# A change to a kernel

A Trainium2 kernel in Tile for eight cores. Each change is traced through the code before it is run; then its result is given, and at the end why.

## The inputs

From the reference program:

~~~python
D_MODEL = 2048
BATCH = 1
SEQ = 256
DEPTH = 1
CHUNK = 64
N_MEM = 256
NORM_EPS = 1e-6
NEG_INF = -1e30
A_HEADS = 8
A_HEAD_DIM = 128
A_WIDTH = A_HEADS * A_HEAD_DIM
A_LEFT_CHUNKS = 8
A_BAND = (A_LEFT_CHUNKS + 1) * CHUNK
REL_CLIP = 128
B_HEADS = 16
B_HEAD_DIM = 64
B_WIDTH = B_HEADS * B_HEAD_DIM
DECAY_LORA = 64
ICLR_LORA = 64
GN_EPS = 64e-5
C_HEADS = 4
C_HEAD_DIM = 256
C_WIDTH = C_HEADS * C_HEAD_DIM
IN_SPLITS = (A_WIDTH,) * 4 + (B_WIDTH,) * 4 + (DECAY_LORA, ICLR_LORA) + (C_WIDTH,) * 2 + (D_MODEL,) * 3
IN_COLS = sum(IN_SPLITS)
kernel_name = "hybrid_chunkattn_rwkv7_memxattn"
_drawn_inputs = setup_float32
def setup_float32(seed: int = 0) -> dict:
    key = jax.random.key(0)
    ks = jax.random.split(key, 32)
    nrm = lambda k, shape, sc: jax.random.normal(k, shape, jnp.float32) * sc
    L = DEPTH
    return {
        "x": nrm(ks[0], (BATCH, SEQ, D_MODEL), 1.0),
        "mem": nrm(ks[1], (BATCH, N_MEM, D_MODEL), 1.0),
        "norm_g": 1.0 + nrm(ks[2], (L, D_MODEL), 0.1),
        "w_in": nrm(ks[3], (L, D_MODEL, IN_COLS), D_MODEL ** -0.5),
        "a_q_g": 1.0 + nrm(ks[4], (L, A_HEAD_DIM), 0.1),
        "a_k_g": 1.0 + nrm(ks[5], (L, A_HEAD_DIM), 0.1),
        "a_rel_bias": nrm(ks[6], (L, A_HEADS, 2 * REL_CLIP + 1), 0.5),
        "w_up_a": nrm(ks[7], (L, A_WIDTH, D_MODEL), A_WIDTH ** -0.5),
        "b_mu_rkv": jax.random.uniform(ks[8], (L, 3, B_WIDTH), jnp.float32),
        "b_mu_w": jax.random.uniform(ks[9], (L, DECAY_LORA), jnp.float32),
        "b_mu_a": jax.random.uniform(ks[10], (L, ICLR_LORA), jnp.float32),
        "b_w0": jax.random.uniform(ks[11], (L, B_WIDTH), jnp.float32, minval=-3.0, maxval=0.5),
        "b_w2": nrm(ks[12], (L, DECAY_LORA, B_WIDTH), 0.1),
        "b_a0": nrm(ks[13], (L, B_WIDTH), 0.5),
        "b_a2": nrm(ks[14], (L, ICLR_LORA, B_WIDTH), 0.1),
        "b_k_k": 0.85 + nrm(ks[15], (L, B_WIDTH), 0.05),
        "b_k_a": 1.0 + nrm(ks[16], (L, B_WIDTH), 0.05),
        "b_r_k": nrm(ks[17], (L, B_HEADS, B_HEAD_DIM), 0.1),
        "b_ln_w": 1.0 + nrm(ks[18], (L, B_WIDTH), 0.1),
        "b_ln_b": nrm(ks[19], (L, B_WIDTH), 0.02),
        "w_up_b": nrm(ks[20], (L, B_WIDTH, D_MODEL), B_WIDTH ** -0.5),
        "mem_norm_g": 1.0 + nrm(ks[21], (L, D_MODEL), 0.1),
        "w_mem_kv": nrm(ks[22], (L, D_MODEL, 2 * C_WIDTH), D_MODEL ** -0.5),
        "c_q_g": 1.0 + nrm(ks[23], (L, C_HEAD_DIM), 0.1),
        "c_k_g": 1.0 + nrm(ks[24], (L, C_HEAD_DIM), 0.1),
        "w_up_c": nrm(ks[25], (L, C_WIDTH, D_MODEL), C_WIDTH ** -0.5),
        "w_o": nrm(ks[26], (L, D_MODEL, D_MODEL), D_MODEL ** -0.5),
    }
def setup_float32(seed=0):
    import zlib
    import numpy as np
    out = dict(_drawn_inputs(seed))
    spreads = {}
    factors = {'a_q_g': 8.0,
     'a_k_g': 8.0,
     'a_rel_bias': 9.303,
     'b_mu_w': 64.0,
     'b_k_k': 64.0,
     'b_k_a': 14.661,
     'b_ln_b': 24.432,
     'mem_norm_g': 8.0,
     'c_q_g': 8.0,
     'c_k_g': 8.0,
     'b_w2': 5.724,
     'b_ln_w': 4.943}
    for name, (base, spread) in spreads.items():
        noise = np.random.default_rng([zlib.crc32(name.encode()), seed]).standard_normal(out[name].shape)
        drawn = base * np.exp(spread * noise) if base else spread * noise
        out[name] = jnp.asarray(drawn.astype(out[name].dtype))
    for name, factor in factors.items():
        out[name] = (out[name] * factor).astype(out[name].dtype)
    return out
def setup_inputs():
    return {k: jnp.asarray(v).astype(jnp.bfloat16) for k, v in setup_float32(0).items()}
~~~

## The kernel

This version passes the check below. Parts that the changes do not touch are left out, as marked.

~~~python
# ... lines 1 to 8 stand in the diff
ALU = mybir.AluOpType
AF = mybir.ActivationFunctionType
X = mybir.AxisListType.X
C8 = ("core_a", "core_b", "hbm")
GROUPS = [list(range(8))]
def input_shard_spec():
    return {
# ... lines 16 to 19 left out
        "w_o": (None, None, C8),
        "b_mu_rkv": (None, None, C8),
        "b_w0": (None, C8),
        "b_a0": (None, C8),
        "b_w2": (None, None, C8),
        "b_a2": (None, None, C8),
        "b_k_k": (None, C8),
        "b_k_a": (None, C8),
        "b_r_k": (None, C8, None),
        "b_ln_w": (None, C8),
        "b_ln_b": (None, C8),
    }
def _consts():
    p = np.arange(128)[:, None]
    f = np.arange(128)[None, :]
    same = lambda b: (p // b) == (f // b)
    up, lo = p < f, p > f
    mats = [
# ... lines 38 to 40 left out
        up & same(16),
        lo & same(16),
    ]
    for b in (16, 32, 64):
        ring = same(2 * b) & ~same(b)
        mats += [up & ring, lo & ring]
# ... lines 47 to 52 stand in the diff
    pid = nc.partition_id()
    par = nc.snap(pid % 2, min_val=0, max_val=1)
    hd = nc.snap(pid // 2, min_val=0, max_val=3)
    bfc_np, u8_np, eye_np = _consts()
    bfc_d = nc.inline_tensor(bfc_np, name="c_bf")
    u8_d = nc.inline_tensor(u8_np, name="c_u8")
# ... lines 59 to 113 stand in the diff
        ld = {}
# ... lines 115 to 161 stand in the diff
        V.memset(oneb[:], 1.0)
        mhalf = st([128, 4], F32, "mhalf")
# ... lines 164 to 181 stand in the diff
            S.activation(jv[:, 0:2048], src[:, 0, :], AF.Square, accum_out=ss[:, 0:1])
            V.scalar_tensor_tensor(jv[:, 2048:4096], src[:, 1, :], 1.0, src[:, 1, :], ALU.mult, ALU.mult, accum_out=ss[:, 1:2])
            V.tensor_scalar(ss[:], ss[:], 1.0 / 2048, 1e-6, ALU.mult, ALU.add)
            rstd = st([128, 2], F32, nm + "rstd")
            rsqrt(rstd[:], ss[:])
            rstd2 = st([128, 2], F32, nm + "rstd2")
            V.tensor_tensor(rstd2[:], rstd[:], rstd[:], ALU.mult)
            for kt in range(16):
                p = pt.tile([128, 256], BF, name="trp", tag="tr")
                for t in range(2):
                    T.transpose(p[:, t * 128:(t + 1) * 128], src[:, t, kt * 128:(kt + 1) * 128], ident)
                if kt % 2:
                    V.tensor_scalar(hT[:, kt, :], p[:], col(gkey, kt), None, ALU.mult)
# ... lines 195 to 206 stand in the diff
                T.matmul(p[:, :] if out is None else p, lhsT=ld[w][:, kt, c0:c0 + 128], rhs=rhs_t[:, kt, :], start=(kt == 0), stop=(kt == 15))
            return p
        def shifted(w, muc, nm):
            p = proj(w, hT)
# ... lines 211 to 217 stand in the diff
            return o
        wdad = shifted("wda", col("muwa"), "wdad")
        td = st([128, 256], BF, "td")
        S.activation(td[0:64, :], wdad[0:64, :], AF.Tanh)
        S.copy(td[64:128, :], wdad[64:128, :])
        tw = st([128, 256], F32, "tw")
        ta = st([128, 256], F32, "ta")
        pw = ps.tile([128, 2, 256], F32, name="pw", tag="sm")
        for i in range(2):
            T.matmul(pw[:, i, :], lhsT=w2p[:, i, :], rhs=td[:], start=True, stop=True)
        S.activation(tw[:], pw[:, 0, :], AF.Tanh, bias=w0h, scale=0.5)
        S.activation(ta[:], pw[:, 1, :], AF.Tanh, bias=a0h, scale=0.5)
        lw = st([128, 256], F32, "lw")
        ce = float(-0.5 * np.exp(-0.5))
        V.tensor_scalar(lw[:], tw[:], ce, ce, ALU.mult, ALU.add)
# ... lines 233 to 237 left out
        for c in range(2):
            V.tensor_tensor_scan(cx[:, c, 1:129], ones[:], lw[:, c * 128:(c + 1) * 128], 0.0, ALU.mult, ALU.add)
            V.tensor_scalar(nmid[:, c:c + 1], cx[:, c, 64:65], -1.0, None, ALU.mult)
            S.activation(Ex[:, c, :], cx[:, c, :], AF.Exp, bias=nmid[:, c:c + 1])
            S.activation(Em[:, c, :], cx[:, c, 1:129], AF.Exp, bias=cx[:, c, 64:65], scale=-1.0)
        kf = shifted("wk", col("mu", 1), "kf")
        sqk = st([128, 256], BF, "sqk")
# ... lines 245 to 253 left out
        rexp = st([128, 2, 2, 64], F32, "rexp")
# ... lines 255 to 257 left out
        kkn = st([128, 256], F32, "kkn")
        V.scalar_tensor_tensor(kkn[:], kf[:], col("b_k_k"), pkn[:], ALU.mult, ALU.mult)
# ... lines 260 to 264 left out
        AR = st([128, 2, 2, 2, 128], BF, "AR")
        G.memset(AR[:], 0)
# ... lines 267 to 269 left out
        for h in range(2):
            r_ = slice(64 * h, 64 * h + 64)
            V.scalar_tensor_tensor(AR[r_, :, h, 0, :], c3(kkn)[r_], -1.0, Ex[r_, :, 0:128], ALU.mult, ALU.mult)
        bt = wk.tile([128, 256], F32, name="bt", tag="bt", bufs=1)
        V.scalar_tensor_tensor(bt[:], ta[:], 1.0, kkn[:], ALU.add, ALU.mult)
        V.scalar_tensor_tensor(BT[:], c3(bt), 0.5, Em[:], ALU.mult, ALU.mult)
        rf = shifted("wr", col("mu", 0), "rf")
        for h in range(2):
            r_ = slice(64 * h, 64 * h + 64)
            V.tensor_tensor(AR[r_, :, h, 1, :], c3(rf)[r_], Ex[r_, :, 1:129], ALU.mult)
# ... lines 280 to 282 left out
        for c in range(2):
            G.memset(NB[c][:], 0)
            G.memset(KB[c][:], 0)
            G.memset(LL[c][:], 0)
# ... lines 287 to 300 stand in the diff
            return cb[:, i:i + 1, :].to_broadcast([128, 2, 128])
        TT_ = [None, None]
        for c in range(2):
            N = NB[c][:, :, 0, :]
            L = LL[c]
            wt = lambda nm, k=2: wk.tile([128, k, 2, 128], BF, name=nm + str(c), tag=nm + str(c), bufs=2)
# ... lines 307 to 310 left out
            for l in range(3):
                G.tensor_tensor(Cm[:, l, 0], N, mb(5 + 2 * l), ALU.mult)
                G.tensor_tensor(Cm[:, l, 1], L[:], mb(6 + 2 * l), ALU.mult)
            P = wt("P")
# ... lines 315 to 327 stand in the diff
                P2 = wt("P")
                V.tensor_tensor(P2[:], P[:], q[:], ALU.add)
# ... lines 330 to 343 stand in the diff
                        T.matmul(q[:, 1, h, :], lhsT=P[:, 0, h, :], rhs=Y[:, 1, h, :], start=True, stop=True)
                P2 = wt("P")
# ... lines 346 to 356 stand in the diff
        rk2 = st([128, 256], BF, "rk2")
# ... lines 358 to 374 stand in the diff
        V.scalar_tensor_tensor(zt[:], cx[:, 0, 128:129], nmid[:, 0:1], cx[:, 1, 64:65], ALU.add, ALU.add)
        S.activation(zfac[:], zt[:], AF.Exp)
        Zs = st([128, 128], BF, "Zs")
        for c in range(2):
            px = ps.tile([128, 128], F32, name="px", tag="sm")
            for h in range(2):
                hs = slice(64 * h, 64 * h + 64)
                T.matmul(px[:, hs], lhsT=KB[c][:, h, 0, :], rhs=tk[:, c, hs], start=True, stop=(c == 0))
                if c:
                    T.matmul(px[:, hs], lhsT=AR[:, c, h, 0, :], rhs=Zs[:, hs], start=False, stop=True)
            xb = st([128, 128], BF, f"xb{c}")
            S.copy(xb[:], px[:])
            pu = ps.tile([128, 128], F32, name="pu", tag="sm")
            for h in range(2):
                hs = slice(64 * h, 64 * h + 64)
                T.matmul(pu[:, hs], lhsT=TT_[c][:, 0, h, :], rhs=xb[:, hs], start=True, stop=True)
            ub = st([128, 128], BF, f"ub{c}")
            S.copy(ub[:], pu[:])
            if c == 0:
                pz = ps.tile([128, 128], F32, name="pz", tag="sm")
                T.matmul(pz[:], lhsT=tk[:, 2, :], rhs=tk[:, 0, :], start=True, stop=False)
                T.matmul(pz[:], lhsT=tk[:, 3, :], rhs=ub[:], start=False, stop=True)
                S.mul(Zs[:], pz[:], zfac[:])
            po = ps.tile([128, 128], F32, name="po", tag="sm")
            for h in range(2):
                hs = slice(64 * h, 64 * h + 64)
                T.matmul(po[:, hs], lhsT=KB[c][:, h, 1, :], rhs=tk[:, c, hs], start=True, stop=False)
                if c:
                    T.matmul(po[:, hs], lhsT=AR[:, c, h, 1, :], rhs=Zs[:, hs], start=False, stop=False)
# ... lines 404 to 410 left out
            V.tensor_scalar(ve[:], bag[:, :, 1], 64e-5, None, ALU.add)
            gr = st([128, 2], F32, f"gr{c}")
            rsqrt(gr[:], ve[:])
            on = st([128, 128], BF, f"on{c}")
# ... lines 415 to 556 stand in the diff
            for d in range(2):
                proj("g" + n, hT, d * 128, out=pg[:, d, :])
            gz = wk.tile([128, 2, 256], F32, name="gz", tag="gz", bufs=1)
# ... lines 560 to 597 stand in the diff
~~~

## The check

Each version is built for the chip and then run in the instruction-level simulator with its race detector on. The run must end, and the outputs must be finite and agree with the reference within bounds. A version can fail by a data race, a semaphore race, a deadlock, NaN or inf, wrong values, a read of memory that it has not written, or a refusal by the build. The simulator fills memory that was never written with NaN and refuses most reads of bytes that still belong to an earlier tile. Tile gives a tile its slot at its first write; tiles of one tag take their slots in the order in which the code first writes them, while other ready work may be reordered; a deadlock over slots is found when the kernel is built.

## Change 1, to the kernel above

~~~diff
--- before.py
+++ after.py
@@ -1,8 +1,9 @@
+from contextlib import ExitStack
 import numpy as np
 import ml_dtypes
 import concourse.bass as bass
 from concourse import mybir
-from concourse.kernels.custom_comms.mesh import tile_mesh_allgather_device
+from concourse.libnrt import PhysicalAddress, get_dma_mask_from_physical, logical_to_physical_core_id
 BF = mybir.dt.bfloat16
 F32 = mybir.dt.float32
 U8 = mybir.dt.uint8
@@ -47,6 +48,23 @@
     bfc = np.concatenate([m.astype(np.float32) for m in mats], 1).astype(ml_dtypes.bfloat16)
     u8 = np.concatenate([up, p <= f, up, p <= f, lo, lo], 1).astype(np.uint8)
     return bfc, u8, np.eye(128, dtype=np.float32)
+def _targets(arm):
+    first = arm.logical - arm.logical % 8
+    taken, res = 0, []
+    for rank in range(8):
+        phys = logical_to_physical_core_id(first + rank, arm.node_id_4, trn_type="TRN2")
+        free = get_dma_mask_from_physical(int(arm) % 128, phys) & ~taken
+        res.append([rank, phys, free])
+    res.sort(key=lambda t: bin(t[2]).count("1"))
+    out = []
+    for rank, phys, free in res:
+        free &= ~taken
+        mine = [e for e in range(16) if free >> e & 1][:2]
+        assert len(mine) == 2
+        mask = sum(1 << e for e in mine)
+        taken |= mask
+        out.append((rank, PhysicalAddress.from_phys(phys, node_id=arm.node_id_4), mask))
+    return out
 def kernel(tc, ins, outs):
     nc = tc.nc
     V, S, G, T, SY = nc.vector, nc.scalar, nc.gpsimd, nc.tensor, nc.sync
@@ -59,55 +77,78 @@
     eye_d = nc.inline_tensor(eye_np, name="c_eye")
     rel_d = nc.dram_tensor("rel_ext", [512], BF)
     with tc.sbuf_pool(name="sb", bufs=1) as sb, tc.sbuf_pool(name="wk", bufs=2) as wk, \
-            tc.psum_pool(name="pm", bufs=4) as pm, tc.psum_pool(name="pt", bufs=2) as pt, \
-            tc.psum_pool(name="ps", bufs=2) as ps:
+            tc.psum_pool(name="pm", bufs=2) as pm, tc.psum_pool(name="pt", bufs=2) as pt, \
+            tc.psum_pool(name="ps", bufs=1) as ps, ExitStack() as stack:
         def st(shape, dt, name, tag=None):
             return sb.tile(shape, dt, name=name, tag=tag or name)
-        def bank(shape, dt=F32):
-            return pm.tile(shape, dt, name="mm", tag="mm")
+        def bank(shape, dt=F32, tag="mm"):
+            return pm.tile(shape, dt, name=tag, tag=tag)
+        full = {n: st([128, 8, 256], BF, "full" + n) for n in "acb"}
+        mfull = [st([128, 8, 2, 128], BF, f"mfull{t}") for t in range(2)]
+        ofull = [st([128, 8, 256], BF, f"ofull{t}") for t in range(2)]
+        shared = [*full.values(), *mfull, *ofull]
+        cc = stack.enter_context(tc.collective(replica_groups=GROUPS, shared_outs=[t[:] for t in shared], sems=7))
+        def send(jobs):
+            for arm in tc.SwitchCoreId([mybir.EngineType.Pool]):
+                me = arm.logical % 8
+                tg = _targets(arm)
+                for k, dst, src in jobs:
+                    cc.remote_dma_fused([
+                        bass.RemoteDMATransfer(
+                            dma_engine_mask=mask, srcs=[src],
+                            dsts=[bass.Dst(dst[:, me, :], rid=pa.rid, pnc=pa.pnc, write_sem=cc.sems[k].sem)])
+                        for _, pa, mask in tg])
+            for k, dst, src in jobs:
+                cc.wait_inc(cc.sems[k], 16, acquire=[dst])
         xt = st([128, 2, 2048], BF, "xt")
         mt_ = st([128, 2, 2048], BF, "mt")
         xv = ins["x"][0].rearrange("(t p) d -> p t d", p=128)
         mv = ins["mem"][0].rearrange("(t p) d -> p t d", p=128)
         for t in range(2):
             SY.dma_start(out=xt[:, t, :], in_=xv[:, t, :])
+        ident_t = st([128, 128], BF, "ident")
+        S.dma_start(out=ident_t[:], in_=bfc_d[:, 0:128])
+        ident = ident_t[:]
+        rowg = {}
+        rmap = {}
+        def rowgroup(g, n):
+            rowg[g] = [st([n, 128], BF, "rows" + g), 0]
+            V.memset(rowg[g][0][:], 0)
+        def addrow(g, key, ap2d, eng=G, c0=0, adv=True):
+            t, row = rowg[g]
+            n = ap2d.shape[0]
+            eng.dma_start(out=t[row:row + n, c0:c0 + ap2d.shape[1]], in_=ap2d)
+            if key:
+                rmap[key] = (g, row)
+            if adv:
+                rowg[g][1] += n
+        rowgroup("a", 16)
+        addrow("a", "ng", ins["norm_g"][0].rearrange("(n f) -> n f", f=128), S)
+        eye = st([128, 128], F32, "eye")
+        S.dma_start(out=eye[:], in_=eye_d[:, :])
         cb = st([128, 11, 128], BF, "cb")
         S.dma_start(out=cb[:], in_=bfc_d[:, :].rearrange("p (n f) -> p n f", f=128))
-        rows = st([64, 128], BF, "rows")
-        V.memset(rows[:], 0)
-        rmap = {}
-        nrow = 0
-        eng = [S, G]
-        ne = 0
-        def addrow(key, ap2d):
-            nonlocal nrow, ne
-            n = ap2d.shape[0]
-            eng[ne % 2].dma_start(out=rows[nrow:nrow + n, 0:ap2d.shape[1]], in_=ap2d)
-            ne += 1
-            rmap[key] = nrow
-            nrow += n
-        addrow("ng", ins["norm_g"][0].rearrange("(n f) -> n f", f=128))
-        addrow("mg", ins["mem_norm_g"][0].rearrange("(n f) -> n f", f=128))
-        addrow("mu", ins["b_mu_rkv"][0])
-        G.dma_start(out=rows[nrow:nrow + 1, 0:64], in_=ins["b_mu_w"][:, :])
-        S.dma_start(out=rows[nrow:nrow + 1, 64:128], in_=ins["b_mu_a"][:, :])
-        rmap["muwa"] = nrow
-        nrow += 1
-        for k in ("b_w0", "b_a0", "b_k_k", "b_k_a"):
-            addrow(k, ins[k][:, :])
-        addrow("b_r_k", ins["b_r_k"][:, :, :].rearrange("o h d -> o (h d)"))
-        for k in ("b_ln_w", "b_ln_b", "a_q_g", "a_k_g"):
-            addrow(k, ins[k][:, :])
-        addrow("cq", ins["c_q_g"][0].rearrange("(n f) -> n f", f=128))
-        addrow("ck", ins["c_k_g"][0].rearrange("(n f) -> n f", f=128))
-        eye = st([128, 128], F32, "eye")
-        G.dma_start(out=eye[:], in_=eye_d[:, :])
         mk8 = st([128, 6, 128], U8, "mk8")
-        G.dma_start(out=mk8[:], in_=u8_d[:, :].rearrange("p (n f) -> p n f", f=128))
+        S.dma_start(out=mk8[:], in_=u8_d[:, :].rearrange("p (n f) -> p n f", f=128))
+        rowgroup("b", 16)
+        addrow("b", None, ins["b_mu_w"][:, :], adv=False)
+        addrow("b", "muwa", ins["b_mu_a"][:, :], c0=64)
+        for k in ("b_w0", "b_a0"):
+            addrow("b", k, ins[k][:, :])
         w2p = st([128, 2, 128], BF, "w2p")
         V.memset(w2p[:], 0)
         G.dma_start(out=w2p[0:64, 0, :], in_=ins["b_w2"][0])
         G.dma_start(out=w2p[64:128, 1, :], in_=ins["b_a2"][0])
+        addrow("b", "mu", ins["b_mu_rkv"][0])
+        for k in ("b_k_k", "b_k_a"):
+            addrow("b", k, ins[k][:, :])
+        rowgroup("c", 32)
+        addrow("c", "mg", ins["mem_norm_g"][0].rearrange("(n f) -> n f", f=128))
+        addrow("c", "b_r_k", ins["b_r_k"][:, :, :].rearrange("o h d -> o (h d)"))
+        for k in ("b_ln_w", "b_ln_b", "a_q_g", "a_k_g"):
+            addrow("c", k, ins[k][:, :])
+        addrow("c", "cq", ins["c_q_g"][0].rearrange("(n f) -> n f", f=128))
+        addrow("c", "ck", ins["c_k_g"][0].rearrange("(n f) -> n f", f=128))
         relr = st([1, 512], BF, "relr")
         G.dma_start(out=relr[:, 0:257], in_=ins["a_rel_bias"][0])
         wv = ins["w_in"][0].rearrange("(kt p) c -> p kt c", p=128)
@@ -115,47 +156,40 @@
         def loadw(name, src, w, tag=None):
             t = st([128, src.shape[1], w], BF, name, tag)
             SY.dma_start(out=t[:], in_=src)
-            ld[name] = t
-        loadw("wda", wv[:, :, 8192:8320], 128)
-        for i, n in ((1, "wk"), (0, "wr"), (2, "wv_"), (3, "wz")):
-            loadw(n, wv[:, :, bass.ds(pid * 128 + 4096 + i * 1024, 128)], 128)
+            ld[name] = t[:]
+        def loadw2(n0, src0, n1, src1, tag):
+            t = st([128, 2, 16, 128], BF, tag)
+            for i, (n, src) in enumerate(((n0, src0), (n1, src1))):
+                SY.dma_start(out=t[:, i], in_=src)
+                ld[n] = t[:, i]
+        bw = lambda i: wv[:, :, bass.ds(pid * 128 + 4096 + i * 1024, 128)]
+        aw = lambda i: wv[:, :, bass.ds(pid * 128 + i * 1024, 128)]
+        loadw2("wda", wv[:, :, 8192:8320], "wk", bw(1), "w01")
+        loadw2("wr", bw(0), "wv_", bw(2), "w23")
+        loadw("wz", bw(3), 128)
         for t in range(2):
             SY.dma_start(out=mt_[:, t, :], in_=mv[:, t, :])
-        for i, n in enumerate(("aq", "ak", "av", "az")):
-            loadw(n, wv[:, :, bass.ds(pid * 128 + i * 1024, 128)], 128)
+        loadw2("aq", aw(0), "ak", aw(1), "w45")
+        loadw("av", aw(2), 128)
+        loadw("az", aw(3), 128)
         mkv = ins["w_mem_kv"][0].rearrange("(kt p) c -> p kt c", p=128)
         loadw("ck", mkv[:, :, bass.ds(hd * 256, 256)], 256)
         loadw("cq", wv[:, :, bass.ds(hd * 256 + 8320, 256)], 256)
         loadw("cv", mkv[:, :, bass.ds(hd * 256 + 1024, 256)], 256)
         loadw("cz", wv[:, :, bass.ds(hd * 256 + 9344, 256)], 256, "mt")
-        for i, n in enumerate(("ga", "gb", "gc")):
-            loadw(n, wv[:, :, bass.ds(pid * 256 + 10368 + i * 2048, 256)], 256, "xt" if i == 2 else None)
-        for n, tg_ in (("a", "wda"), ("c", "wk"), ("b", "wr")):
-            loadw("up" + n, ins["w_up_" + n][0].rearrange("(kt p) c -> p kt c", p=128), 256, tg_)
-        wo_v = ins["w_o"][0].rearrange("(kt p) c -> p kt c", p=128)
-        loadw("wo0", wo_v[:, 0:8, :], 256, "wv_")
-        loadw("wo1", wo_v[:, 8:16, :], 256, "wz")
-        xres = st([128, 2, 256], BF, "xres")
-        SY.dma_start(out=xres[:], in_=xv[:, :, bass.ds(pid * 256, 256)])
-        ident = cb[:, 0, :]
-        prp = pt.tile([128, 64], BF, name="prp", tag="tr")
-        T.transpose(prp[:], rows[:], ident[0:64, 0:64])
-        par_c = st([128, 64], F32, "parc")
-        V.tensor_copy(par_c[:], prp[:])
+        for i, (n, tg_) in enumerate((("ga", "w01"), ("gb", "w23"), ("gc", "xt"))):
+            loadw(n, wv[:, :, bass.ds(pid * 256 + 10368 + i * 2048, 256)], 256, tg_)
+        par_c = {}
+        def param_cols(g):
+            t, n = rowg[g][0], rowg[g][0].shape[0]
+            prp = pt.tile([128, n], BF, name="prp", tag="tr")
+            T.transpose(prp[:], t[:], ident[0:n, 0:n])
+            par_c[g] = st([128, n], F32, "parc" + g)
+            V.tensor_copy(par_c[g][:], prp[:])
         def col(key, i=0):
-            r = rmap[key] + i
-            return par_c[:, r:r + 1]
-        drv = st([128, 12], F32, "drv")
-        V.tensor_scalar(drv[:, 0:1], col("b_w0"), 0.5, None, ALU.mult)
-        V.tensor_scalar(drv[:, 1:2], col("b_a0"), 0.5, None, ALU.mult)
-        V.tensor_scalar(drv[:, 2:3], col("b_k_a"), 0.5, None, ALU.mult)
-        V.tensor_scalar(drv[:, 3:4], col("b_k_a"), -0.5, 1.0, ALU.mult, ALU.add)
-        V.scalar_tensor_tensor(drv[:, 4:5], col("a_q_g"), float(128 ** -0.5), col("a_k_g"), ALU.mult, ALU.mult)
-        for d in range(2):
-            V.scalar_tensor_tensor(drv[:, 5 + d:6 + d], col("cq", d), 0.0625, col("ck", d), ALU.mult, ALU.mult)
-        w0h, a0h, kah, kab, gga = (drv[:, i:i + 1] for i in range(5))
-        rkb = st([128, 128], BF, "rkb")
-        V.tensor_scalar(rkb[:], cb[:, 2, :], col("b_r_k"), None, ALU.mult)
+            g, r_ = rmap[key]
+            return par_c[g][:, r_ + i:r_ + i + 1]
+        param_cols("a")
         ones = st([128, 128], F32, "ones")
         V.memset(ones[:], 1.0)
         oneb = st([128, 1], BF, "oneb")
@@ -164,18 +198,7 @@
         G.memset(mhalf[:], -0.5)
         def rsqrt(out, in_):
             G.tensor_tensor(out, in_, mhalf[:, 0:in_.shape[1]], ALU.pow)
-        V.tensor_copy(relr[:, 257:512], relr[:, 256:257].to_broadcast([1, 255]))
-        G.dma_start(out=rel_d[:].rearrange("(o f) -> o f", o=1), in_=relr[:])
-        hank = st([128, 256], BF, "hank")
-        hsrc = bass.AP(tensor=rel_d[:].tensor, offset=1, ap=[[1, 128], [1, 256]])
-        G.dma_start(out=hank[:], in_=hsrc)
-        bia = st([128, 2, 128], F32, "bia")
-        pb = ps.tile([128, 2, 128], F32, name="pb", tag="sm")
-        for d in range(2):
-            T.matmul(pb[:, d, :], lhsT=hank[:, 128 - d * 128:256 - d * 128], rhs=cb[:, 1, :], start=True, stop=True)
-        V.tensor_copy(bia[:], pb[:])
-        V.memset(bia[0:64, 1, 64:128], -1e30)
-        def prep(src, gkey, nm):
+        def prep(src, gkey, nm, tag="sm"):
             hT = st([128, 16, 256], BF, nm + "T")
             jv = hT[:].rearrange("p k t -> p (k t)")
             ss = st([128, 2], F32, nm + "ss")
@@ -195,12 +218,19 @@
                 else:
                     S.mul(hT[:, kt, :], p[:], col(gkey, kt))
             bc = st([128, 256], F32, nm + "bc")
-            pb_ = ps.tile([128, 256], F32, name="pbc", tag="sm")
+            pb_ = ps.tile([128, 256], F32, name="pbc", tag=tag)
             for t in range(2):
                 T.matmul(pb_[:, t * 128:(t + 1) * 128], lhsT=rstd[:, t:t + 1].to_broadcast([128, 128]), rhs=eye[:], start=True, stop=True)
             S.copy(bc[:], pb_[:])
             return rstd, rstd2, hT, bc
         rstd, rstd2, hT, rbc = prep(xt, "ng", "x")
+        param_cols("b")
+        drv = st([128, 12], F32, "drv")
+        V.tensor_scalar(drv[:, 0:1], col("b_w0"), 0.5, None, ALU.mult)
+        V.tensor_scalar(drv[:, 1:2], col("b_a0"), 0.5, None, ALU.mult)
+        V.tensor_scalar(drv[:, 2:3], col("b_k_a"), 0.5, None, ALU.mult)
+        V.tensor_scalar(drv[:, 3:4], col("b_k_a"), -0.5, 1.0, ALU.mult, ALU.add)
+        w0h, a0h, kah, kab = (drv[:, i:i + 1] for i in range(4))
         def proj(w, rhs_t, c0=0, n=256, out=None):
             p = bank([128, n]) if out is None else out
             for kt in range(16):
@@ -211,7 +241,7 @@
             pr = wk.tile([128, 257], F32, name="pr", tag="pr", bufs=1)
             V.memset(pr[:, 0:1], 0)
             V.tensor_tensor(pr[:, 1:257], p[:], rbc[:], ALU.mult)
-            d = wk.tile([128, 256], F32, name="dd", tag="dd")
+            d = wk.tile([128, 256], F32, name="dd", tag="dd", bufs=1)
             V.tensor_tensor(d[:], pr[:, 0:256], pr[:, 1:257], ALU.subtract)
             o = st([128, 256], F32, nm)
             V.scalar_tensor_tensor(o[:], d[:], muc, pr[:, 1:257], ALU.mult, ALU.add)
@@ -287,14 +317,14 @@
         m4 = mk8[:, 0:4, :]
         for c in range(2):
             arc = AR[:, c].rearrange("p h a t -> p (h a t)")
-            p1 = bank([128, 512])
+            p1 = bank([128, 512], tag="bb")
             T.matmul(p1[:], lhsT=BT[:, c, :], rhs=arc, start=True, stop=True)
             V.copy_predicated(NB[c][:].rearrange("p h a t -> p (h a) t"), m4, p1[:].rearrange("p (n t) -> p n t", t=128))
-            p3 = bank([128, 2, 128])
+            p3 = bank([128, 2, 128], tag="bb")
             for h in range(2):
                 T.matmul(p3[:, h, :], lhsT=AR[:, c, h, 0, :], rhs=BT[:, c, :], start=True, stop=True)
             V.copy_predicated(LL[c][:], mk8[:, 4:6, :], p3[:])
-            p2 = bank([128, 512])
+            p2 = bank([128, 512], tag="bb")
             T.matmul(p2[:], lhsT=KT[:, c, :], rhs=arc, start=True, stop=True)
             V.copy_predicated(KB[c][:].rearrange("p h a t -> p (h a) t"), m4, p2[:].rearrange("p (n t) -> p n t", t=128))
         def mb(i):
@@ -315,13 +345,13 @@
             V.tensor_tensor(P[:].rearrange("p k h t -> p (k h) t"), D[:].rearrange("p k h t -> p (k h) t"),
                             cb[:, 0:1, :].to_broadcast([128, 4, 128]), ALU.add)
             for rnd in range(3):
-                q = bank([128, 2, 2, 128])
+                q = bank([128, 2, 2, 128], tag="bb")
                 for h in range(2):
                     T.matmul(q[:, 0, h, :], lhsT=D[:, 1, h, :], rhs=D[:, 0, h, :], start=True, stop=True)
                     T.matmul(q[:, 1, h, :], lhsT=D[:, 0, h, :], rhs=D[:, 1, h, :], start=True, stop=True)
                 D = wt("D")
                 S.copy(D[:], q[:])
-                q = bank([128, 2, 2, 128])
+                q = bank([128, 2, 2, 128], tag="bb")
                 for h in range(2):
                     T.matmul(q[:, 0, h, :], lhsT=D[:, 1, h, :], rhs=P[:, 0, h, :], start=True, stop=True)
                     T.matmul(q[:, 1, h, :], lhsT=D[:, 0, h, :], rhs=P[:, 1, h, :], start=True, stop=True)
@@ -330,14 +360,14 @@
                 P = P2
             for l in range(3):
                 k = 2 if l < 2 else 1
-                q = bank([128, 2, 2, 128])
+                q = bank([128, 2, 2, 128], tag="bb")
                 for h in range(2):
                     T.matmul(q[:, 0, h, :], lhsT=Cm[:, l, 1, h, :], rhs=P[:, 0, h, :], start=True, stop=True)
                     if k == 2:
                         T.matmul(q[:, 1, h, :], lhsT=Cm[:, l, 0, h, :], rhs=P[:, 1, h, :], start=True, stop=True)
                 Y = wt("Y")
                 S.copy(Y[:, 0:k], q[:, 0:k])
-                q = bank([128, 2, 2, 128])
+                q = bank([128, 2, 2, 128], tag="bb")
                 for h in range(2):
                     T.matmul(q[:, 0, h, :], lhsT=P[:, 1, h, :], rhs=Y[:, 0, h, :], start=True, stop=True)
                     if k == 2:
@@ -346,11 +376,30 @@
                 V.tensor_tensor(P2[:, 0:k], P[:, 0:k], q[:, 0:k], ALU.add)
                 P = P2
             TT_[c] = P
+        param_cols("c")
+        drv2 = st([128, 12], F32, "drv2")
+        V.scalar_tensor_tensor(drv2[:, 4:5], col("a_q_g"), float(128 ** -0.5), col("a_k_g"), ALU.mult, ALU.mult)
+        for d in range(2):
+            V.scalar_tensor_tensor(drv2[:, 5 + d:6 + d], col("cq", d), 0.0625, col("ck", d), ALU.mult, ALU.mult)
+        gga = drv2[:, 4:5]
+        rkb = st([128, 128], BF, "rkb")
+        V.tensor_scalar(rkb[:], cb[:, 2, :], col("b_r_k"), None, ALU.mult)
+        V.tensor_copy(relr[:, 257:512], relr[:, 256:257].to_broadcast([1, 255]))
+        G.dma_start(out=rel_d[:].rearrange("(o f) -> o f", o=1), in_=relr[:])
+        hank = st([128, 256], BF, "hank")
+        hsrc = bass.AP(tensor=rel_d[:].tensor, offset=1, ap=[[1, 128], [1, 256]])
+        G.dma_start(out=hank[:], in_=hsrc)
+        bia = st([128, 2, 128], F32, "bia")
+        pb = ps.tile([128, 2, 128], F32, name="pb", tag="sa")
+        for d in range(2):
+            T.matmul(pb[:, d, :], lhsT=hank[:, 128 - d * 128:256 - d * 128], rhs=cb[:, 1, :], start=True, stop=True)
+        V.tensor_copy(bia[:], pb[:])
+        V.memset(bia[0:64, 1, 64:128], -1e30)
         vf = shifted("wv_", col("mu", 2), "vf")
         vb = st([128, 256], BF, "vb")
         S.copy(vb[:], vf[:])
         tk = st([128, 4, 128], BF, "tk")
-        ptk = pt.tile([128, 4, 128], BF, name="ptk", tag="tr")
+        ptk = ps.tile([128, 4, 128], BF, name="ptk", tag="sm")
         for i, src in enumerate((vb[:, 0:128], vb[:, 128:256], KT[:, 0, :], BT[:, 0, :])):
             T.transpose(ptk[:, i, :], src, ident)
         S.copy(tk[:], ptk[:])
@@ -358,17 +407,149 @@
         V.tensor_tensor(rk2[:], rf[:], k2[:], ALU.mult)
         pbn = ps.tile([128, 256], F32, name="pbn", tag="sm")
         T.matmul(pbn[:], lhsT=rkb[:], rhs=rk2[:], start=True, stop=True)
-        bv = st([128, 256], F32, "bv")
+        bv = st([128, 256], BF, "bv")
         V.tensor_tensor(bv[:], pbn[:], vf[:], ALU.mult)
         def silu2(p, bcast, nm, n=256):
             zr = wk.tile([128, n], F32, name="zr", tag="zr", bufs=1)
             V.tensor_tensor(zr[:], p, bcast, ALU.mult)
-            tz = wk.tile([128, n], F32, name="tz", tag="tz")
+            tz = wk.tile([128, n], F32, name="tz", tag="tz", bufs=1)
             S.activation(tz[:], zr[:], AF.Tanh, scale=0.5)
-            o = st([128, n], F32, nm)
+            o = st([128, n], BF, nm)
             V.scalar_tensor_tensor(o[:], tz[:], 1.0, zr[:], ALU.add, ALU.mult)
             return o
         szb = silu2(proj("wz", hT)[:], rbc[:], "szb")
+        mrstd, mrstd2, mT, mbc = prep(mt_, "mg", "m", "sa")
+        def stats(sq_list, n, r, r2, nm, dim):
+            pq = ps.tile([128, n], F32, name="pq", tag="sa")
+            for i, slabs in enumerate(sq_list):
+                for j, sl in enumerate(slabs):
+                    T.matmul(pq[:, i:i + 1], lhsT=sl, rhs=oneb[:], start=(j == 0), stop=(j == len(slabs) - 1))
+            a = st([128, n], F32, nm + "a")
+            V.scalar_tensor_tensor(a[:], pq[:], 1.0 / dim, r2, ALU.mult, ALU.mult)
+            V.tensor_scalar(a[:], a[:], 1e-6, None, ALU.add)
+            b = st([128, n], F32, nm + "b")
+            rsqrt(b[:], a[:])
+            o = st([128, n], F32, nm + "o")
+            V.tensor_tensor(o[:], b[:], r, ALU.mult)
+            return o
+        def bcast(o, nm):
+            pb_ = ps.tile([128, 256], F32, name="pbb", tag="sa")
+            for t in range(2):
+                T.matmul(pb_[:, t * 128:(t + 1) * 128], lhsT=o[:, t:t + 1].to_broadcast([128, 128]), rhs=eye[:], start=True, stop=True)
+            b = st([128, 256], F32, nm, {"rkbc": "lw", "rckb": "ta"}[nm])
+            S.copy(b[:], pb_[:])
+            return b
+        pq_ = proj("aq", hT)
+        qa = st([128, 256], F32, "qa")
+        S.copy(qa[:], pq_[:])
+        sqa = st([128, 2, 256], BF, "sqa", "wdad")
+        S.activation(sqa[:, 0, :], qa[:], AF.Square)
+        pk_ = proj("ak", hT)
+        S.activation(sqa[:, 1, :], pk_[:], AF.Square)
+        rq = stats([[sqa[:, 0, t * 128:(t + 1) * 128]] for t in range(2)], 2, rstd[:], rstd2[:], "rq", 128)
+        rk = stats([[sqa[:, 1, t * 128:(t + 1) * 128]] for t in range(2)], 2, rstd[:], rstd2[:], "rk_", 128)
+        rkb_ = bcast(rk, "rkbc")
+        ka = st([128, 256], F32, "ka", "rexp")
+        V.scalar_tensor_tensor(ka[:], pk_[:], gga, rkb_[:], ALU.mult, ALU.mult)
+        va = st([128, 2, 128], BF, "va")
+        pv = bank([128, 2, 128])
+        for t in range(2):
+            for kt in range(16):
+                T.matmul(pv[:, t, :], lhsT=hT[:, kt, t * 128:(t + 1) * 128], rhs=ld["av"][:, kt, :], start=(kt == 0), stop=(kt == 15))
+        for t in range(2):
+            S.mul(va[:, t, :], pv[:, t, :], rstd[:, t:t + 1])
+        sza = silu2(proj("az", hT)[:], rbc[:], "sza")
+        def softmax_T(sc, nk, nm, from_ps=None):
+            mx = st([128, 1], F32, nm + "mx")
+            V.tensor_reduce(mx[:], sc, X, ALU.max, negate=True)
+            pe = wk.tile([128, 256], F32, name="pe", tag="pe", bufs=1)
+            rs = st([128, 1], F32, nm + "rs")
+            if from_ps is None:
+                S.activation(pe[:, 0:nk], sc, AF.Exp, bias=mx[:], accum_out=rs[:])
+            else:
+                V.tensor_tensor(mx[:], mx[:], from_ps, ALU.mult)
+                S.activation(pe[:, 0:nk], sc, AF.Exp, bias=mx[:], scale=from_ps, accum_out=rs[:])
+            ri = st([128, 1], F32, nm + "ri")
+            V.reciprocal(ri[:], rs[:])
+            pn = wk.tile([128, 256], BF, name="pn", tag="pn")
+            V.tensor_scalar(pn[:, 0:nk], pe[:, 0:nk], ri[:], None, ALU.mult)
+            pp = pt.tile([128, 2, 128], BF, name="pp", tag="tr")
+            n = nk // 128
+            for k in range(n):
+                T.transpose(pp[:, k, :], pn[:, k * 128:(k + 1) * 128], ident)
+            o = st([128, n, 128], BF, nm + "T")
+            S.copy(o[:], pp[:, 0:n, :])
+            return o
+        pya = bank([128, 256])
+        for t in range(2):
+            nk = 128 * (t + 1)
+            psc = ps.tile([128, 256], F32, name="psc", tag="sa")
+            T.matmul(psc[:, 0:nk], lhsT=qa[:, t * 128:(t + 1) * 128], rhs=ka[:, 0:nk], start=True, stop=True)
+            sc = wk.tile([128, 256], F32, name="sc", tag="sc", bufs=1)
+            b_ap = bia[:].rearrange("p d k -> p (d k)")[:, 256 - nk:256]
+            V.scalar_tensor_tensor(sc[:, 0:nk], psc[:, 0:nk], rq[:, t:t + 1], b_ap, ALU.mult, ALU.add)
+            pT = softmax_T(sc[:, 0:nk], nk, f"sa{t}")
+            for k in range(t + 1):
+                T.matmul(pya[:, t * 128:(t + 1) * 128], lhsT=va[:, k, :], rhs=pT[:, k, :], start=(k == 0), stop=(k == t))
+        ya = st([128, 256], BF, "ya")
+        V.tensor_tensor(ya[:], pya[:], sza[:], ALU.mult)
+        hq = st([128, 16, 128], BF, "hq", "wz")
+        V.tensor_copy(hq[:], hT[:, :, bass.ds(par * 128, 128)])
+        rbq = st([128, 128], F32, "rbq", "sqk")
+        V.tensor_copy(rbq[:], rbc[:, bass.ds(par * 128, 128)])
+        rsq = st([128, 2], F32, "rsq")
+        V.tensor_copy(rsq[:, 0:1], rstd[:, bass.ds(par, 1)])
+        V.tensor_copy(rsq[:, 1:2], rstd2[:, bass.ds(par, 1)])
+        pck = bank([128, 2, 256])
+        for d in range(2):
+            proj("ck", mT, d * 128, out=pck[:, d, :])
+        sqc = st([128, 2, 256], BF, "sqc", "tw")
+        S.activation(sqc[:], pck[:], AF.Square)
+        rck = stats([[sqc[:, d, t * 128:(t + 1) * 128] for d in range(2)] for t in range(2)], 2, mrstd[:], mrstd2[:], "rck", 256)
+        rcb = bcast(rck, "rckb")
+        kc = st([128, 2, 256], F32, "kc")
+        for d in range(2):
+            V.scalar_tensor_tensor(kc[:, d, :], pck[:, d, :], drv2[:, 5 + d:6 + d], rcb[:], ALU.mult, ALU.mult)
+        pcq = bank([128, 2, 128])
+        for d in range(2):
+            proj("cq", hq, d * 128, out=pcq[:, d, :])
+        qc = st([128, 2, 128], F32, "qc")
+        S.copy(qc[:], pcq[:])
+        sqq = st([128, 2, 128], BF, "sqq")
+        S.activation(sqq[:], qc[:], AF.Square)
+        rcq = stats([[sqq[:, d, :] for d in range(2)]], 1, rsq[:, 0:1], rsq[:, 1:2], "rcq", 256)
+        pcs = ps.tile([128, 256], F32, name="pcs", tag="sa")
+        for d in range(2):
+            T.matmul(pcs[:], lhsT=qc[:, d, :], rhs=kc[:, d, :], start=(d == 0), stop=(d == 1))
+        pTc = softmax_T(pcs[:], 256, "scc", from_ps=rcq[:])
+        pcv = bank([128, 2, 256])
+        for m in range(2):
+            for kt in range(16):
+                T.matmul(pcv[:, m, :], lhsT=mT[:, kt, m * 128:(m + 1) * 128], rhs=ld["cv"][:, kt, :], start=(kt == 0), stop=(kt == 15))
+        vc = st([128, 2, 256], BF, "vc")
+        for m in range(2):
+            S.mul(vc[:, m, :], pcv[:, m, :], mrstd[:, m:m + 1])
+        pcz = bank([128, 2, 128])
+        for d in range(2):
+            proj("cz", hq, d * 128, out=pcz[:, d, :])
+        zrc = st([128, 2, 128], F32, "zrc", "kf")
+        V.tensor_tensor(zrc[:], pcz[:], rbq[:].unsqueeze(1).to_broadcast([128, 2, 128]), ALU.mult)
+        tzc = st([128, 2, 128], F32, "tzc", "kkn")
+        S.activation(tzc[:], zrc[:], AF.Tanh, scale=0.5)
+        szc = st([128, 2, 128], F32, "szc")
+        V.scalar_tensor_tensor(szc[:], tzc[:], 1.0, zrc[:], ALU.add, ALU.mult)
+        pyc = bank([128, 2, 128])
+        for d in range(2):
+            for m in range(2):
+                T.matmul(pyc[:, d, :], lhsT=vc[:, m, d * 128:(d + 1) * 128], rhs=pTc[:, m, :], start=(m == 0), stop=(m == 1))
+        yc = st([128, 256], BF, "yc")
+        V.tensor_tensor(yc[:].rearrange("p (d q) -> p d q", d=2), pyc[:], szc[:], ALU.mult)
+        for n, tg_ in (("a", "av"), ("c", "az"), ("b", "wz")):
+            loadw("up" + n, ins["w_up_" + n][0].rearrange("(kt p) c -> p kt c", p=128), 256, tg_)
+        loadw("wo", ins["w_o"][0].rearrange("(kt p) c -> p kt c", p=128), 256, "w45")
+        xres = st([128, 2, 256], BF, "xres", "vf")
+        SY.dma_start(out=xres[:], in_=xv[:, :, bass.ds(pid * 256, 256)])
+        send([(0, full["a"][:], ya[:]), (1, full["c"][:], yc[:])])
         yb = st([128, 256], BF, "yb")
         zfac = st([128, 1], F32, "zfac")
         zt = st([128, 1], F32, "zt")
@@ -415,142 +596,12 @@
             for h in range(2):
                 hs = slice(64 * h, 64 * h + 64)
                 V.tensor_scalar(on[:, hs], po[:, hs], bag[:, h, 0:1], gr[:, h:h + 1], ALU.subtract, ALU.mult)
-            pot = pt.tile([128, 128], BF, name="pot", tag="tr")
+            pot = ps.tile([128, 128], BF, name="pot", tag="sm")
             T.transpose(pot[:], on[:], ident)
             cs = slice(128 * c, 128 * c + 128)
             y1 = wk.tile([128, 128], F32, name="y1", tag="y1")
             V.scalar_tensor_tensor(y1[:], pot[:], col("b_ln_w"), bv[:, cs], ALU.mult, ALU.add)
             V.scalar_tensor_tensor(yb[:, cs], y1[:], col("b_ln_b"), szb[:, cs], ALU.add, ALU.mult)
-        mrstd, mrstd2, mT, mbc = prep(mt_, "mg", "m")
-        def stats(sq_list, n, r, r2, nm, dim):
-            pq = ps.tile([128, n], F32, name="pq", tag="sm")
-            for i, slabs in enumerate(sq_list):
-                for j, sl in enumerate(slabs):
-                    T.matmul(pq[:, i:i + 1], lhsT=sl, rhs=oneb[:], start=(j == 0), stop=(j == len(slabs) - 1))
-            a = st([128, n], F32, nm + "a")
-            V.scalar_tensor_tensor(a[:], pq[:], 1.0 / dim, r2, ALU.mult, ALU.mult)
-            V.tensor_scalar(a[:], a[:], 1e-6, None, ALU.add)
-            b = st([128, n], F32, nm + "b")
-            rsqrt(b[:], a[:])
-            o = st([128, n], F32, nm + "o")
-            V.tensor_tensor(o[:], b[:], r, ALU.mult)
-            return o
-        def bcast(o, nm):
-            pb_ = ps.tile([128, 256], F32, name="pbb", tag="sm")
-            for t in range(2):
-                T.matmul(pb_[:, t * 128:(t + 1) * 128], lhsT=o[:, t:t + 1].to_broadcast([128, 128]), rhs=eye[:], start=True, stop=True)
-            b = st([128, 256], F32, nm)
-            S.copy(b[:], pb_[:])
-            return b
-        pq_ = proj("aq", hT)
-        qa = st([128, 256], F32, "qa")
-        S.copy(qa[:], pq_[:])
-        sqa = st([128, 2, 256], BF, "sqa")
-        S.activation(sqa[:, 0, :], qa[:], AF.Square)
-        pk_ = proj("ak", hT)
-        S.activation(sqa[:, 1, :], pk_[:], AF.Square)
-        rq = stats([[sqa[:, 0, t * 128:(t + 1) * 128]] for t in range(2)], 2, rstd[:], rstd2[:], "rq", 128)
-        rk = stats([[sqa[:, 1, t * 128:(t + 1) * 128]] for t in range(2)], 2, rstd[:], rstd2[:], "rk", 128)
-        rkb_ = bcast(rk, "rkbc")
-        ka = st([128, 256], F32, "ka")
-        V.scalar_tensor_tensor(ka[:], pk_[:], gga, rkb_[:], ALU.mult, ALU.mult)
-        va = st([128, 2, 128], BF, "va")
-        pv = bank([128, 2, 128])
-        for t in range(2):
-            for kt in range(16):
-                T.matmul(pv[:, t, :], lhsT=hT[:, kt, t * 128:(t + 1) * 128], rhs=ld["av"][:, kt, :], start=(kt == 0), stop=(kt == 15))
-        for t in range(2):
-            S.mul(va[:, t, :], pv[:, t, :], rstd[:, t:t + 1])
-        sza = silu2(proj("az", hT)[:], rbc[:], "sza")
-        def softmax_T(sc, nk, nm, from_ps=None):
-            mx = st([128, 1], F32, nm + "mx")
-            V.tensor_reduce(mx[:], sc, X, ALU.max, negate=True)
-            pe = wk.tile([128, 256], F32, name="pe", tag="pe")
-            rs = st([128, 1], F32, nm + "rs")
-            if from_ps is None:
-                S.activation(pe[:, 0:nk], sc, AF.Exp, bias=mx[:], accum_out=rs[:])
-            else:
-                V.tensor_tensor(mx[:], mx[:], from_ps, ALU.mult)
-                S.activation(pe[:, 0:nk], sc, AF.Exp, bias=mx[:], scale=from_ps, accum_out=rs[:])
-            ri = st([128, 1], F32, nm + "ri")
-            V.reciprocal(ri[:], rs[:])
-            pn = wk.tile([128, 256], BF, name="pn", tag="pn")
-            V.tensor_scalar(pn[:, 0:nk], pe[:, 0:nk], ri[:], None, ALU.mult)
-            pp = pt.tile([128, 2, 128], BF, name="pp", tag="tr")
-            n = nk // 128
-            for k in range(n):
-                T.transpose(pp[:, k, :], pn[:, k * 128:(k + 1) * 128], ident)
-            o = st([128, n, 128], BF, nm + "T")
-            S.copy(o[:], pp[:, 0:n, :])
-            return o
-        pya = bank([128, 256])
-        for t in range(2):
-            nk = 128 * (t + 1)
-            psc = ps.tile([128, 256], F32, name="psc", tag="sm")
-            T.matmul(psc[:, 0:nk], lhsT=qa[:, t * 128:(t + 1) * 128], rhs=ka[:, 0:nk], start=True, stop=True)
-            sc = wk.tile([128, 256], F32, name="sc", tag="sc")
-            b_ap = bia[:].rearrange("p d k -> p (d k)")[:, 256 - nk:256]
-            V.scalar_tensor_tensor(sc[:, 0:nk], psc[:, 0:nk], rq[:, t:t + 1], b_ap, ALU.mult, ALU.add)
-            pT = softmax_T(sc[:, 0:nk], nk, f"sa{t}")
-            for k in range(t + 1):
-                T.matmul(pya[:, t * 128:(t + 1) * 128], lhsT=va[:, k, :], rhs=pT[:, k, :], start=(k == 0), stop=(k == t))
-        ya = st([128, 256], BF, "ya")
-        V.tensor_tensor(ya[:], pya[:], sza[:], ALU.mult)
-        hq = st([128, 16, 128], BF, "hq", "az")
-        V.tensor_copy(hq[:], hT[:, :, bass.ds(par * 128, 128)])
-        rbq = st([128, 128], F32, "rbq")
-        V.tensor_copy(rbq[:], rbc[:, bass.ds(par * 128, 128)])
-        rsq = st([128, 2], F32, "rsq")
-        V.tensor_copy(rsq[:, 0:1], rstd[:, bass.ds(par, 1)])
-        V.tensor_copy(rsq[:, 1:2], rstd2[:, bass.ds(par, 1)])
-        pck = bank([128, 2, 256])
-        for d in range(2):
-            proj("ck", mT, d * 128, out=pck[:, d, :])
-        sqc = st([128, 2, 256], BF, "sqc")
-        S.activation(sqc[:], pck[:], AF.Square)
-        rck = stats([[sqc[:, d, t * 128:(t + 1) * 128] for d in range(2)] for t in range(2)], 2, mrstd[:], mrstd2[:], "rck", 256)
-        rcb = bcast(rck, "rckb")
-        kc = st([128, 2, 256], F32, "kc")
-        for d in range(2):
-            V.scalar_tensor_tensor(kc[:, d, :], pck[:, d, :], drv[:, 5 + d:6 + d], rcb[:], ALU.mult, ALU.mult)
-        pcq = bank([128, 2, 128])
-        for d in range(2):
-            proj("cq", hq, d * 128, out=pcq[:, d, :])
-        qc = st([128, 2, 128], F32, "qc")
-        S.copy(qc[:], pcq[:])
-        sqq = st([128, 2, 128], BF, "sqq")
-        S.activation(sqq[:], qc[:], AF.Square)
-        rcq = stats([[sqq[:, d, :] for d in range(2)]], 1, rsq[:, 0:1], rsq[:, 1:2], "rcq", 256)
-        pcs = ps.tile([128, 256], F32, name="pcs", tag="sm")
-        for d in range(2):
-            T.matmul(pcs[:], lhsT=qc[:, d, :], rhs=kc[:, d, :], start=(d == 0), stop=(d == 1))
-        pTc = softmax_T(pcs[:], 256, "scc", from_ps=rcq[:])
-        pcv = bank([128, 2, 256])
-        for m in range(2):
-            for kt in range(16):
-                T.matmul(pcv[:, m, :], lhsT=mT[:, kt, m * 128:(m + 1) * 128], rhs=ld["cv"][:, kt, :], start=(kt == 0), stop=(kt == 15))
-        vc = st([128, 2, 256], BF, "vc")
-        for m in range(2):
-            S.mul(vc[:, m, :], pcv[:, m, :], mrstd[:, m:m + 1])
-        pcz = bank([128, 2, 128])
-        for d in range(2):
-            proj("cz", hq, d * 128, out=pcz[:, d, :])
-        zrc = st([128, 2, 128], F32, "zrc")
-        V.tensor_tensor(zrc[:], pcz[:], rbq[:].unsqueeze(1).to_broadcast([128, 2, 128]), ALU.mult)
-        tzc = st([128, 2, 128], F32, "tzc")
-        S.activation(tzc[:], zrc[:], AF.Tanh, scale=0.5)
-        szc = st([128, 2, 128], F32, "szc")
-        V.scalar_tensor_tensor(szc[:], tzc[:], 1.0, zrc[:], ALU.add, ALU.mult)
-        pyc = bank([128, 2, 128])
-        for d in range(2):
-            for m in range(2):
-                T.matmul(pyc[:, d, :], lhsT=vc[:, m, d * 128:(d + 1) * 128], rhs=pTc[:, m, :], start=(m == 0), stop=(m == 1))
-        yc = st([128, 256], BF, "yc")
-        V.tensor_tensor(yc[:].rearrange("p (d q) -> p d q", d=2), pyc[:], szc[:], ALU.mult)
-        full = {}
-        for n, y in (("a", ya), ("c", yc), ("b", yb)):
-            full[n] = st([128, 8, 256], BF, "full" + n, "a" + {"a": "q", "c": "k", "b": "v"}[n])
-            tile_mesh_allgather_device(tc, full[n][:], y[:], "R p f -> S p R f", replica_groups=GROUPS)
         tg = {}
         for n in ("a", "b", "c"):
             pg = bank([128, 2, 256])
@@ -560,38 +611,40 @@
             V.tensor_tensor(gz[:], pg[:], rbc[:].unsqueeze(1).to_broadcast([128, 2, 256]), ALU.mult)
             tg[n] = st([128, 2, 256], BF, "tg" + n)
             S.activation(tg[n][:], gz[:], AF.Tanh, scale=0.5)
-        acc = None
-        mer = st([128, 2, 256], BF, "mer")
-        for i, n in enumerate(("a", "c", "b")):
+        def up(n):
             pu_ = bank([128, 2, 256])
             for d in range(2):
                 for kt in range(8):
                     if n == "c":
                         h, dt = kt // 2, kt % 2
                         rhs = full["c"][:, 2 * h:2 * h + 2, dt * 128:(dt + 1) * 128]
+                        o_ = pu_[:, d, :].rearrange("p (a b) -> p a b", a=2)
                     else:
-                        rhs = full[n][:, kt, :]
-                    T.matmul(pu_[:, d, :].rearrange("p (a b) -> p a b", a=2) if n == "c" else pu_[:, d, :],
-                             lhsT=ld["up" + n][:, kt, d * 128:(d + 1) * 128], rhs=rhs, start=(kt == 0), stop=(kt == 7))
-            m_ = st([128, 2, 256], F32, "m" + n, {"a": "kc", "c": "AR", "b": "Cm0"}[n])
-            V.scalar_tensor_tensor(m_[:], tg[n][:], 1.0, pu_[:], ALU.add, ALU.mult)
-            if i == 0:
-                acc = m_
-            else:
-                dst = mer if i == 2 else st([128, 2, 256], F32, "acc")
-                V.tensor_tensor(dst[:], acc[:], m_[:], ALU.add)
-                acc = dst
-        mfull = st([128, 8, 512], BF, "mfull", "ck")
-        tile_mesh_allgather_device(tc, mfull[:], mer[:].rearrange("p d t -> p (d t)"), "R p f -> S p R f", replica_groups=GROUPS)
+                        rhs, o_ = full[n][:, kt, :], pu_[:, d, :]
+                    T.matmul(o_, lhsT=ld["up" + n][:, kt, d * 128:(d + 1) * 128], rhs=rhs, start=(kt == 0), stop=(kt == 7))
+            return pu_
+        acc = st([128, 2, 256], F32, "ma", "kc")
+        V.scalar_tensor_tensor(acc[:], tg["a"][:], 1.0, up("a")[:], ALU.add, ALU.mult)
+        m_ = st([128, 2, 256], F32, "mc", "Cm0")
+        V.scalar_tensor_tensor(m_[:], tg["c"][:], 1.0, up("c")[:], ALU.add, ALU.mult)
+        acc2 = st([128, 2, 256], F32, "acc2", "Cm1")
+        V.tensor_tensor(acc2[:], acc[:], m_[:], ALU.add)
+        send([(2, full["b"][:], yb[:])])
+        pub = up("b")
+        mer = st([128, 2, 2, 128], BF, "mer")
+        for t in range(2):
+            ts = slice(t * 128, (t + 1) * 128)
+            mb_ = wk.tile([128, 2, 128], F32, name="mb_", tag="mb_")
+            V.scalar_tensor_tensor(mb_[:], tg["b"][:, :, ts], 1.0, pub[:, :, ts], ALU.add, ALU.mult)
+            V.tensor_tensor(mer[:, t], acc2[:, :, ts], mb_[:], ALU.add)
+        send([(3 + t, mfull[t][:].rearrange("p r d f -> p r (d f)"), mer[:, t].rearrange("p d f -> p (d f)")) for t in range(2)])
         ob = st([128, 2, 256], BF, "ob")
         for t in range(2):
             pf = bank([128, 256])
             for kt in range(16):
-                o_ = (kt % 2) * 256 + t * 128
-                T.matmul(pf[:], lhsT=mfull[:, kt // 2, o_:o_ + 128], rhs=ld["wo0" if kt < 8 else "wo1"][:, kt % 8, :], start=(kt == 0), stop=(kt == 15))
+                T.matmul(pf[:], lhsT=mfull[t][:, kt // 2, kt % 2, :], rhs=ld["wo"][:, kt, :], start=(kt == 0), stop=(kt == 15))
             V.scalar_tensor_tensor(ob[:, t, :], pf[:], 0.25, xres[:, t, :], ALU.mult, ALU.add)
-        ofull = st([128, 8, 512], BF, "ofull", "cq")
-        tile_mesh_allgather_device(tc, ofull[:], ob[:].rearrange("p t c -> p (t c)"), "R p f -> S p R f", replica_groups=GROUPS)
+        send([(5 + t, ofull[t][:], ob[:, t, :]) for t in range(2)])
         ov = outs[0][0].rearrange("(t p) (r c) -> p t r c", p=128, r=8)
         for t in range(2):
-            SY.dma_start(out=ov[:, t], in_=ofull[:, :, t * 256:(t + 1) * 256])
+            SY.dma_start(out=ov[:, t], in_=ofull[t][:])
~~~

### Trace

1. Diff inventory.
- Imports and `_targets(arm)`: per receiver, a rank, an address and a two-engine mask.
- Pools: `pm` 4→2 with tags "mm" and "bb"; `ps` 2→1 with "sm" and "sa"; `pt` unchanged.
- `shared`: seven buffers of [128, 8, 256] BF size, seven semaphores, helper `send`.
- Parameter rows split into "a" (16), "b" (16), "c" (32); separate `ident`.
- Weights paired in w01, w23, w45; ga/gb/gc on w01/w23/xt.
- bias table, `drv2`, `rkb` moved after the chain; `dd`, `tz`, `pe`, `sc` to one buffer; `bv` and silu outputs to BF.
- Attention and memory branches moved before the recurrence; many tags reused.
- `up`, per-token-half `mer`, `mfull[t]`, `ofull[t]`; five sends' worth of data replaced by four `send` calls.

2. PSUM count. mm 2 + bb 2 + tr 2 + sm 1 + sa 1 = 8 banks. The largest tile, [128, 2, 256] F32, is 2048 B, one bank. Eight banks per partition is exactly what the Trainium skill's PSUM page gives.

3. Can one-slot "sm" block? In a recurrence trip: px is read by `S.copy(xb[:], px[:])`, pu by `S.copy(ub[:], pu[:])`, pz (c = 0 only) by `S.mul(Zs[:], pz[:], zfac[:])`. po stays live until both `on` writes; pot is first written by `T.transpose(pot[:], on[:], ident)`, which needs `on` anyway. pot is read by y1, then px of c = 1 takes the slot. No tile needs a later one. ptk and pbn are each read before the next. The lines around pkn (245 to 257) are left out, so that stretch is unverified.

4. One-slot "sa": pb → bia, pbc → bc, pq → `a` twice, pbb → b, psc twice → sc, pq, pbb, pq → `a`, pcs. pcs is held through `softmax_T`, whose PSUM is `pp` on "tr"; its rcq was computed earlier. Each reader depends only on tiles already filled.

5. "mm" with two slots: pk_ outlives aq, since `ka` reads it after stats and bcast on "sa". pv then takes the other slot and az follows. pya is first written after psc and softmax, with no mm write between. pck lives until kc, before pcq. Gate tiles are released by gz; up("a"), up("c"), up("b") and pf follow in code order. "bb": p1, p3, p2 and the q tiles are each consumed by one copy or add before a third is needed. No slot cycle appears.

6. Do bits get cleared under an open group? In px at c = 1, h = 0 runs start=True then start=False to completion, then h = 1 starts and clears bank bits; h = 0's data stays, because the skill says only bits are cleared. stats finishes column i before i + 1. pz's two matmuls are consecutive in one group on its own bank.

7. Parameter rows. "a": 2048/128 = 16 rows. "b": b_mu_w into row 0 columns 0:64 with adv=False, b_mu_a into row 0 columns 64:128, then w0 at 1, a0 at 2, mu at 3–5, k_k at 6, k_a at 7: eight of 16. "c": mg 0–15, r_k 16, four singles 17–20, cq 21–22, ck 23–24: 25 of 32. Each group is memset first, so spare rows are zero. `param_cols("a")` precedes prep x, "b" precedes drv and `shifted("wda", ...)`, "c" precedes gga, rkb, `col("mu", 2)`'s neighbours and prep m with "mg". Every `col` finds a filled table.

8. Weight slots on the SY queue: cz waits on "mt" until prep of mt_ has read it; ga waits for wda and wk projections, gb for wr and wv_, gc for xt. Those come after cz in the code. Does anything prep m needs lie behind cz? It needs mt_, group "c" (Pool queue), ident and eye (ACT queue): no. upa/upc wait for av/az projections; upb is third on "wz" after wz and hq, and hq's last reader, pcz, precedes it. wo waits for aq and ak. xres waits for vf's readers vb and bv, both before it. Nothing upstream needs these late loads.

9. Alias sizes: sqa and wdad 1024 B; ka and rexp 1024; rbq 128×4 = 512 and sqk 256×2 = 512; sqc and tw; zrc, tzc, kf, kkn at 1024; acc 2048 on kc 2048. Late readers? The visible readers of lw, tw, ta, kf and kkn stand before the chain; lines 260 to 264 also stand there. The old "rkb" tag clash between stats and the bonus tile is gone through nm "rk_". stats' "rckb" and bcast's tile on "ta" now sit on different tags, so the two do not wait on each other.

10. SBUF: eight 8 KiB weight or input slots, three of 4 KiB, 28 KiB shared, and two hT of 8 KiB make about 120 KiB. Visible small and work tiles add roughly 70 to 75 KiB. That leaves several KiB under about 208, but left-out lines prevent an exact sum.

11. Semaphores. Each job sends eight transfers, one per receiver including self, each on a two-engine mask. A receiver gets 8 × 2 = 16 increments if each engine posts one, matching `cc.wait_inc(cc.sems[k], 16, acquire=[dst])`. Indices 0, 1, 2, 3+t, 5+t cover 0 to 6 once each, equal to `sems=7`. No semaphore serves two waits, so no foreign increment can satisfy one.

12. Could a peer write into bytes still in use? All seven destinations have their own tags, never aliased, and are registered in `shared_outs`. Sender `me` writes only `dst[:, me, :]`. The readiness handshake sits inside `tc.collective`; the Trainium skill does not say how it works. Sources ya, yc, yb, mer and ob are never rewritten.

13. Cross-core waiting: both sends of a call precede its waits. The wait for a and c can hold Pool while the recurrence needs `rsqrt` there, but every peer's a and c depend only on earlier code. yb depends on no peer. mer needs 0, 1, 2; ob needs 3 and 4. The order is acyclic and the same on all cores.

14. `_targets`: 8 × 2 = 16 engines, disjoint through `taken`, most constrained first. The route masks are unseen, so whether `assert len(mine) == 2` holds for every arm cannot be shown from the text.

15. Values. Old merged index (kt % 2)·256 + t·128 becomes `mfull[t][:, kt // 2, kt % 2, :]`, and mer is stored [t, d, f]; kt = 0, 7, 15 give ranks 0, 3, 7 and d = 0, 1, 1. wo keeps kt 0–15 in one tile. ofull[t] is [p, r, c], equal to ov[:, t]. bv, szb and sza in BF add a rounding next to outputs already BF, a small error.

16. Weighing: no visible race, cycle, unwritten read or index error. The riskiest new access is the remote write into `full`, `mfull` and `ofull`, closed by the dedicated tiles and `wait_inc(..., 16, acquire=[dst])`. Residual doubt lies in the mask assertion and the unsummed SBUF, then in left-out "sm" users. The forecast is that the version passes.

Verdict before the run: it passes the check (chance of passing: 73 in 100).

### Result

The version passed the check.

## Why change 1 passed

A near version deadlocked:

~~~text
concourse.bass_interp.DeadlockException: Deadlock detected!
Tile rkb_896 (needed by I-897, InstTensorTensor from kernel.py::205) is waiting for a slot of tag 'rkb' (without tag= or offset=, a tile's tag is its name) of pool 'sb' (bufs=1); all of that tag's slots are held by rkb_689.
Tile hq_1007 (needed by I-1008, InstTensorCopy from kernel.py::502) is waiting for a slot of tag 'wz' of pool 'sb' (bufs=1); all of that tag's slots are held by upb_233.
Tile vf_723 (needed by I-724, InstTensorScalarPtr from kernel.py::252) is waiting for a slot of tag 'vf' (without tag= or offset=, a tile's tag is its name) of pool 'sb' (bufs=1); all of that tag's slots are held by xres_237.
[cut]
~~~

From that version to this one:

~~~diff
--- before.py
+++ after.py
@@ -180,9 +180,4 @@
         for i, (n, tg_) in enumerate((("ga", "w01"), ("gb", "w23"), ("gc", "xt"))):
             loadw(n, wv[:, :, bass.ds(pid * 256 + 10368 + i * 2048, 256)], 256, tg_)
-        for n, tg_ in (("a", "av"), ("c", "az"), ("b", "wz")):
-            loadw("up" + n, ins["w_up_" + n][0].rearrange("(kt p) c -> p kt c", p=128), 256, tg_)
-        loadw("wo", ins["w_o"][0].rearrange("(kt p) c -> p kt c", p=128), 256, "w45")
-        xres = st([128, 2, 256], BF, "xres", "vf")
-        SY.dma_start(out=xres[:], in_=xv[:, :, bass.ds(pid * 256, 256)])
         par_c = {}
         def param_cols(g):
@@ -453,5 +448,5 @@
         S.activation(sqa[:, 1, :], pk_[:], AF.Square)
         rq = stats([[sqa[:, 0, t * 128:(t + 1) * 128]] for t in range(2)], 2, rstd[:], rstd2[:], "rq", 128)
-        rk = stats([[sqa[:, 1, t * 128:(t + 1) * 128]] for t in range(2)], 2, rstd[:], rstd2[:], "rk", 128)
+        rk = stats([[sqa[:, 1, t * 128:(t + 1) * 128]] for t in range(2)], 2, rstd[:], rstd2[:], "rk_", 128)
         rkb_ = bcast(rk, "rkbc")
         ka = st([128, 256], F32, "ka", "rexp")
@@ -550,4 +545,9 @@
         yc = st([128, 256], BF, "yc")
         V.tensor_tensor(yc[:].rearrange("p (d q) -> p d q", d=2), pyc[:], szc[:], ALU.mult)
+        for n, tg_ in (("a", "av"), ("c", "az"), ("b", "wz")):
+            loadw("up" + n, ins["w_up_" + n][0].rearrange("(kt p) c -> p kt c", p=128), 256, tg_)
+        loadw("wo", ins["w_o"][0].rearrange("(kt p) c -> p kt c", p=128), 256, "w45")
+        xres = st([128, 2, 256], BF, "xres", "vf")
+        SY.dma_start(out=xres[:], in_=xv[:, :, bass.ds(pid * 256, 256)])
         send([(0, full["a"][:], ya[:]), (1, full["c"][:], yc[:])])
         yb = st([128, 256], BF, "yb")
~~~

The order most easily broken is that of late tiles sharing old tags. A one-buffer tag gives its slot to tiles in the order in which the code first writes them (the stated Tile rule; the deadlock message shows it at work).

Here `loadw("up" + n, ...)`, `loadw("wo", ...)` and `SY.dma_start(out=xres[:], ...)` stand after `yc`. So `vf` and `hq` come before `xres` and `upb`, whose slots open after `vb`/`bv` and the `pcz` matmuls.

The near version placed these loads with the early weights. `xres_237` then held "vf" until `ob`, which needs `mer`, `up("b")`, `yb` and therefore `vf_723`: a cycle. `upb_233` held "wz" until `up("b")`, which needs `yb` and so `vf`, while `hq_1007` waited for it.

The message also names 'rkb'. `stats` names its tile `nm + "b"`, so "rk" met the bonus tile `rkb`. That bonus tile is freed by the `pbn` matmul, which follows `ptk` on "sm", and `ptk` needs `vf`. So this wait is likely a consequence. The kernel before the change had the same clash and passed, with no late load on "vf". The "rk_" rename alone was not run.

The trace in hindsight. Step 8 decided it: "xres waits for vf's readers vb and bv, both before it", and upb comes "third on "wz" after wz and hq". Step 13 is false in "The wait for a and c can hold Pool": by default `cc.wait_inc` only declares a coming count and holds no engine; later accesses to the `acquire=` buffers wait. Step 14 left the mask assertion open, and step 10 the space sum, where 70 to 75 KiB was an estimate; the pass settles both for the simulated build. Step 3 left the `pkn` lines open, and step 9 rests partly on left-out lines; the run met no fault there. Step 12's readiness handshake was a guess, unanswered by the skill pages, and a simulator pass settles nothing about the chip.

To carry over. When a load is put on a one-buffer tag that an earlier tile still needs, check that the code first writes the earlier tile before the load. If the load comes first, its last reader must not depend on that earlier tile; here `ob`, the reader of `xres`, does depend on `vf`, so the order decides.
